# A change to a kernel

A Trainium2 kernel in raw Bass. Each change is traced through the code before it is run; then its result is given, and at the end why.

## The inputs

From the reference program:

~~~python
D_MODEL = 2048
BATCH = 1
SEQ = 256
DEPTH = 1
N_MIXERS = 2
N_HEADS = 16
HEAD_DIM = 128
N_KV_GROUPS = 4
HEADS_PER_GROUP = N_HEADS // N_KV_GROUPS
CMP_BLOCK = 32
CMP_STRIDE = 16
CMP_HIDDEN = 2 * HEAD_DIM
SEL_BLOCK = 64
SEL_TOPK = 16
WINDOW = 512
Q_BLOCK = 128
N_GATES = 3
KV_WIDTH = N_KV_GROUPS * HEAD_DIM
NSA_IN_COLS = N_HEADS * HEAD_DIM + 6 * KV_WIDTH + N_GATES * N_HEADS
REL_BUCKETS = 32
REL_MAX_DIST = 128
SSM_GROUP = 16
SSM_GROUPS = D_MODEL // SSM_GROUP
SSM_STATE = 64
D_FF = ((8 * D_MODEL + 2) // 3 + 255) // 256 * 256
N_NSA_LAYERS = (DEPTH + N_MIXERS - 1) // N_MIXERS
N_S5_LAYERS = DEPTH // N_MIXERS
RMS_EPS = 1e-6
NEG_INF = -1e30
FORCE_SCORE = 1e9
CHUNK = 64
MLSTM_HEADS = 8
MLSTM_WIDTH = D_MODEL
MLSTM_HEAD_DIM = MLSTM_WIDTH // MLSTM_HEADS
QK_CONV_WIDTH = 4
POOL_GROUPS = 4
POOL_WIDTH = D_MODEL // 2
POOL_GROUP_DIM = POOL_WIDTH // POOL_GROUPS
POOL_WINDOWS = (2, 4, 8, 16)
_drawn_inputs = setup_inputs
def setup_inputs(seed=0):
    out = dict(first_inputs(seed))
    for name, value in second_inputs(seed + 1).items():
        if name != "x":
            out[name + "_2"] = value
    return out
def setup_inputs(seed=0):
    import zlib
    import numpy as np
    out = dict(_drawn_inputs(seed))
    spreads = {}
    factors = {'mix_norm_g': 3.259,
     'cmp_pos_k': 7.917,
     'mlstm_i_bias_2': 64.0,
     'qk_conv_b_2': 8.0,
     'mlstm_norm_w_2': 3.088,
     'ffn_norm_g': 4.253,
     'cmp_pos_v': 2.715}
    for name, (base, spread) in spreads.items():
        noise = np.random.default_rng([zlib.crc32(name.encode()), seed]).standard_normal(out[name].shape)
        drawn = base * np.exp(spread * noise) if base else spread * noise
        out[name] = jnp.asarray(drawn.astype(out[name].dtype))
    for name, factor in factors.items():
        out[name] = (out[name] * factor).astype(out[name].dtype)
    return out
~~~

## The kernel

This version passes the check below. Parts that the changes do not touch are left out, as marked.

~~~python
import math
from contextlib import ExitStack, contextmanager
import numpy as np
import concourse.bass as bass
from concourse import mybir
F32 = mybir.dt.float32
F32R = mybir.dt.float32r
ACT = mybir.ActivationFunctionType
ALU = mybir.AluOpType
P = 128
S = 256
D = 2048
TT = S // P
KT = D // P
HEADS, GROUPS, DH = 16, 4, 128
HPG = HEADS // GROUPS
CB, CS = 32, 16
NC = (S - CB) // CS + 1
BUCKETS, MAX_DIST = 32, 128
FF = 5632
FKT = FF // P
CH = 2 * DH
MH, MD = 8, 256
# ... lines 24 to 27 left out
BLK, FT = 512, 4
HB, HT = BLK // 2, FT // 2
CC = 1024
NB = KT // 2
ND = FKT // 2
RING = 4
AHEAD = 3
NUP = FF // BLK
NML = 6 * NB
NMG = 3 * NB + NB // 2
# ... lines 38 to 40 left out
C_Q = C_VC + 4 * NB
C_OUT = C_Q + 4 * NB
C_UP = C_OUT + 4 * NB
C_DOWN = C_UP + 2 * NUP * NB
C_ML = C_DOWN + 4 * ND
C_MG = C_ML + 1 + 4 * NML
C_WO = C_MG + 4 * NMG
CHUNKS = C_WO + 4 * NB
# ... lines 49 to 61 stand in the diff
TRI = P + S
KC = 16
# ... lines 64 to 69 left out
MIX, FFN, FINAL, PRE = range(4)
WARM_UP = 14
ATT_SLOTS = 12
def real(gi, n):
    return n < HPG and (not isinstance(gi, int) or gi * HPG + n >= 0)
class Pos:
    def __init__(self, base, i=0, n=0):
        if isinstance(i, int):
            base, i, n = base + i * n, 0, 0
        assert n % RING == 0
        self.base, self.i, self.n = base, i, n
    def at(self, j):
        return self.base + j if self.n == 0 else self.i * self.n + (self.base + j)
    def slot(self, j):
        return (self.base + j) % RING
    def lap(self, j):
        lap = (self.base + j) // RING
        return lap if self.n == 0 else self.i * (self.n // RING) + lap
    def exists(self, j):
        return self.n != 0 or self.base + j < CHUNKS
    def after_first_lap(self, j):
        return self.n != 0 or self.base + j >= RING
class Chain:
    def __init__(self, engine, done):
        self.engine, self.done, self.start, self.k, self.i, self.per = engine, done, 0, 0, 0, 0
    def link(self, instruction):
        self.k += 1
        instruction.then_inc(self.done, 1)
        base = self.start + self.k
        self.engine.wait_ge(self.done, base if isinstance(self.i, int) else self.i * self.per + base)
# ... lines 100 to 108 left out
def program(nc, d):
    ctx = ExitStack()
    def sb(name, shape, dt=F32, scope=ctx):
        return scope.enter_context(nc.sbuf_tensor(name, shape, dt))
    def sem(name):
        return ctx.enter_context(nc.semaphore(name))
    raw = [sb(f"raw{n}", [P, CC]) for n in range(RING)]
    w_hl = [sb(f"w_hl{n}", [P, 2, CC], F32R) for n in range(RING)]
    x_hl = sb("x_hl", [P, KT, 2, S], F32R)
    h = sb("h", [P, KT, S])
    ident = sb("ident", [P, P])
    ones = sb("ones", [P, P])
    gains = sb("gains", [P, 4, KT])
    gain2 = sb("gain2", [P, KT])
    stat = sb("stat", [P, 2, S])
    sq = sb("sq", [P, FT, S])
    cross = sb("cross", [P, HT, S])
    rms = sb("rms", [P, 4, S + TT])
    rtmp = sb("rtmp", [P, S + TT])
# ... lines 128 to 152 left out
            o_hl = sb("o_hl", [P, HEADS, 2, S], F32R, scope=s1c)
# ... lines 154 to 165 left out
        f_hl = sb("f_hl", [P, FKT, 2, S], F32R, scope=s2)
        f_a = sb("f_a", [P, TT, BLK], scope=s2)
        f_b = sb("f_b", [P, TT, BLK], scope=s2)
        f_squares = f_a[:, :, :].rearrange("p t c -> p (t c)").rearrange("p (f s) -> p f s", f=FT)
    with ExitStack() as s3:
# ... lines 171 to 198 left out
        with ExitStack() as s3b:
            m_hl = sb("m_hl", [P, KT, 2, S], F32R, scope=s3b)
            m_a = sb("m_a", [P, TT, BLK], scope=s3b)
            m_b = sb("m_b", [P, TT, BLK], scope=s3b)
# ... lines 203 to 209 stand in the diff
        post_var = sb("post_var", [P, TT], scope=s4)
        post = sb("post", [P, TT], scope=s4)
# ... lines 212 to 215 left out
    sets = [ctx.enter_context(nc.psum_tensor(f"set{n}", [P, 2 * BLK], F32)) for n in range(2)]
    m_01 = ctx.enter_context(nc.psum_tensor("misc01", [P, 2 * BLK], F32))
# ... lines 218 to 220 left out
    hi_ready, lo_ready = sem("hi_ready"), sem("lo_ready")
    chunks_done = sem("chunks_done")
    taken = sem("taken")
# ... lines 224 to 229 left out
    xh_ready, x_ready = sem("xh_ready"), sem("x_ready")
    sq_ready, stats_ready, stats_sum = sem("sq_ready"), sem("stats_ready"), sem("stats_sum")
    var_ready, rms_ready = sem("var_ready"), sem("rms_ready")
# ... lines 233 to 239 left out
    pt_done, pt_ready, o_done, o_ready = sem("pt_done"), sem("pt_ready"), sem("o_done"), sem("o_ready")
    up_sig, ft_done, fh_ready, f_ready = sem("up_sig"), sem("ft_done"), sem("fh_ready"), sem("f_ready")
# ... lines 242 to 252 left out
    mn_var, mn_root, o_sig, zg_sig = sem("mn_var"), sem("mn_root"), sem("o_sig"), sem("zg_sig")
    yat_done = sem("yat_done")
    ya_made, yah_ready, ya_ready = sem("ya_made"), sem("yah_ready"), sem("ya_ready")
# ... lines 256 to 262 stand in the diff
    x_sq = [sq[:, :, :], q_t[:, :, :]] + [k_flat[:, n * FT * S:(n + 1) * FT * S].rearrange("p (a s) -> p a s", s=S) for n in range(2)]
    def sums(unit):
        both = sets[unit % 2][:, :].rearrange("p (f m s) -> p f m s", f=HT, m=2)
        return both[:, :, 0, :], both[:, :, 1, :]
    def row(n):
        return rms[:, n, 0:S]
    def rows(n, count=FT):
        return row(n).unsqueeze(1).to_broadcast([P, count, S])
    def col(n, t):
        return rms[:, n, S + t:S + t + 1]
    def flat(ap):
        return ap.rearrange("p a b -> p (a b)")
    def parts(at, j):
        w, whole = w_hl[at.slot(j)], raw[at.slot(j)][:, :]
        if at.n == 0 and at.at(j) in NARROW:
# ... lines 278 to 283 stand in the diff
    def up_set(b):
        return sets[(B_UP + b) % 2][:, :].rearrange("p (t c) -> p t c", t=TT)
# ... lines 286 to 288 left out
    def piece(tile, t, q):
        return tile[:, t, q * BLK:(q + 1) * BLK]
    def ml_block(i, b):
        if isinstance(i, int) and i == 0 and b == 0:
            return Pos(C_ML), B_ML
        return Pos(C_ML + 1 + b * NB, i, NML), B_ML + 1 + i * ML_PART + ML_UNITS[b]
# ... lines 295 to 321 left out
        for t, q, ready, count in ((0, 0, y_ready, 1), (0, 1, y_ready, 2), (0, 2, y2_ready, 1), (0, 3, y2_ready, 2),
                                   (1, 0, y_ready, 3), (1, 1, y_ready, 4), (1, 2, y2_ready, 3), (1, 3, y_ready, 5)):
# ... lines 324 to 327 left out
    def _(pool):
        own = Chain(pool, pool_own)
        g = nc.gpsimd
        for dst, name in ((rel[0:BUCKETS, :], "rel"), (ohd[:, :], "ohd")):
# ... lines 332 to 337 left out
        for dst, name in ((w2[:, :, :, :], "w2"), (pos[:, :, :], "pos"), (valid[:, :], "valid")):
# ... lines 339 to 349 left out
        def load_bias(gi):
            pool.dma_start(bias_g[:, :, :], bias[:, bass.ds(gi * HPG, HPG), :]).then_inc(bg_in, 16)
        def group(gi, first=False, last_group=False):
            for n in range(HPG):
# ... lines 354 to 364 left out
                for b, t, lo, w in ((1, 0, O_SEL, P), (1, 1, O_SEL + P, S), (2, 0, O_WIN, P), (2, 1, O_WIN + P, S)):
                    last = g.tensor_tensor(pr[:, lo:lo + w], pr[:, lo:lo + w],
# ... lines 367 to 372 stand in the diff
        group(0, first=True)
# ... lines 374 to 377 left out
        for dst, name in ((sel, "sel"), (causal, "causal"), (tri, "tri"), (g_bias[:, :], "g_bias"), (head_gain[:, :], "head_gain")):
            pool.dma_start(dst, d[name]).then_inc(decay_in, 16)
# ... lines 380 to 382 left out
        with pool.Fori(1, 4) as i:
            pool.wait_ge(cur_free, i)
# ... lines 385 to 394 stand in the diff
        a = nc.scalar.activation
        def split(at, j):
            if not at.exists(j):
                return
            act.wait_ge(raw_ready[at.slot(j)], (at.lap(j) + 1) * 16)
# ... lines 400 to 402 left out
            a(high, whole, ACT.Copy).then_inc(hi_ready, 1)
        def take_cross(done, unit, src, dst):
            act.wait_ge(chunks_done, done)
            if not isinstance(unit, int) or unit > 0:
                act.wait_ge(taken, unit)
            a(dst, src, ACT.Copy).then_inc(crossed, 1)
        def splits(at, count, extras=None, unit=None, the_set=0):
            for j in range(count):
                split(at, j + AHEAD)
                if unit is not None and j == count // 2:
                    take_cross(at.at(j), unit, sums(the_set)[1], cross[:, :, :])
                if extras and j in extras:
# ... lines 415 to 423 stand in the diff
        def square(dst, src, free, scale=1.0):
            if free is not None:
                act.wait_ge(stats_ready, free)
            return a(dst, src, ACT.Square, scale=scale)
        act.dma_start(gains[:, :, :], d["gains"]).then_inc(gains_in, 16)
# ... lines 429 to 480 left out
        def take_pt(gi, n):
# ... lines 482 to 488 left out
            a(prob_t[:, 1, :], m[3][:, 0:TRI], ACT.Copy).then_inc(pt_ready, 1)
# ... lines 490 to 499 left out
        def attentions(gi, slots=NB):
            return {s: lambda s=s: attention(gi, s) for s in range(slots)}
        splits(Pos(C_Q), NB, {0: lambda: hidden_gelu(1)}, B_Q, B_Q)
        splits(Pos(C_Q + NB), NB, attentions(0), B_Q + 2, B_Q)
# ... lines 504 to 525 stand in the diff
                act.wait_ge(rms_ready, 2)
# ... lines 527 to 529 left out
            splits(Pos(C_UP + NB, i, 2 * NB), NB)
# ... lines 531 to 548 stand in the diff
            last.then_inc(done, 1)
# ... lines 550 to 553 left out
        def ya_high(i):
            act.wait_ge(yat_done, i + 1)
            for f in range(FT):
                kt = i * FT + f
# ... lines 558 to 564 stand in the diff
                act.wait_ge(first_normed, 1)
            else:
                act.wait_ge(taken, ml_block(i, 0)[1] + 2)
# ... lines 568 to 575 left out
            def yb_high():
                act.wait_ge(yb_made, i + 1)
                a(yb_hl[:, bass.ds(i * 2, 2), 0, :], t2[:, 2:4, :], ACT.Copy).then_inc(ybh_ready, 1)
# ... lines 579 to 619 left out
        def merged_high(i):
            act.wait_ge(mgt_done, i + 1)
            a(m_hl[:, bass.ds(i * FT, FT), 0, :], by_features, ACT.Copy).then_inc(mh2_ready, 1)
# ... lines 623 to 632 left out
            splits(Pos(C_MG + 3 * NB, i, NMG), NB // 2)
# ... lines 634 to 644 stand in the diff
            elif t == 0:
# ... lines 646 to 652 left out
        def scale_out(t, q):
            a(piece(y_t, t, q), piece(y_t, t, q), ACT.Copy, scale=post[:, t:t + 1]).then_inc(y_scaled, 1)
        def post_root(t):
            act.wait_ge(post_var_ready, t + 1)
# ... lines 657 to 664 stand in the diff
        post_root(0)
# ... lines 666 to 675 left out
    def _(dve):
        own = Chain(dve, dve_own)
        v = nc.vector
        tt, stt = v.tensor_tensor, v.scalar_tensor_tensor
        def split(at, j):
# ... lines 681 to 684 left out
            tt(low, whole, high.bitcast(F32), ALU.subtract).then_inc(lo_ready, 1)
        def splits(at, count, extras=None, urgent=None, half=None):
            for j in range(count):
                if urgent and j in urgent:
                    urgent[j]()
                split(at, j + AHEAD)
                if half and j == count // 2:
                    dve.wait_ge(chunks_done, at.at(count // 2))
                    half()
                if extras and j in extras:
                    extras[j]()
            dve.wait_ge(chunks_done, at.at(count))
        def psum(number):
            return sets[number % 2][:, :].rearrange("p (f s) -> p f s", f=FT)
        def summed(dst, unit, the_set, no_cross):
            dve.wait_ge(crossed, unit + (1 - no_cross))
# ... lines 701 to 710 stand in the diff
            own.link(v.tensor_scalar(rtmp[:, 0:width], m[bank][:, 0:width], 1.0 / D, EPS, ALU.mult, ALU.add))
            v.reciprocal(rtmp[:, 0:width], rtmp[:, 0:width]).then_inc(var_ready, 1)
# ... lines 713 to 723 left out
        tt(w_hl[0][:, 1, BLK:], raw[0][:, BLK:], w_hl[0][:, 0, BLK:].bitcast(F32), ALU.subtract).then_inc(lo_ready, 1)
# ... lines 725 to 731 left out
        def add_squares(src, k, count, first):
            dve.wait_ge(sq_ready, count)
            own.link(tt(src[:, 0:2, :], src[:, 0:2, :], src[:, 2:4, :], ALU.add))
            if first:
                last = tt(stat[:, k, :], src[:, 0, :], src[:, 1, :], ALU.add)
            else:
                own.link(tt(src[:, 0, :], src[:, 0, :], src[:, 1, :], ALU.add))
                last = tt(stat[:, k, :], stat[:, k, :], src[:, 0, :], ALU.add)
            last.then_inc(stats_ready, 1)
        def take(unit, the_set, no_cross, dst, norm, scale=None):
# ... lines 742 to 746 left out
        def take_block(at, unit, the_set, no_cross, dst, norm, scale=None, free=None, **steps):
# ... lines 748 to 754 left out
        def take_tokens(number, dsts, norm, width=BLK):
# ... lines 756 to 901 left out
        def take_head(gi, n):
# ... lines 903 to 905 left out
            src = m[1][:, 0:S].rearrange(halves, t=TT)[:, :, ::-1]
# ... lines 907 to 909 left out
            tt(low, src, high.bitcast(F32), ALU.subtract).then_inc(o_ready, 1)
        def heads_out(gi, slots=NB):
            return {2 * n: lambda n=n: take_head(gi, n - 3) for n in range((slots + 1) // 2) if real(gi, n - 3)}
# ... lines 913 to 919 left out
        def softmaxes(gi, slots=NB):
            return {2 * n + 1: lambda n=n: softmax_step(gi, n) for n in range(slots // 2)}
        q_scale = DH ** -0.5
        take_block(Pos(C_Q), B_Q, B_Q, NO_CROSS_Q, q_t[:, :, ::-1], MIX, q_scale, extras={3: hidden, 6: compressed})
        take_block(Pos(C_Q + NB), B_Q + 2, B_Q, NO_CROSS_Q, q_t[:, :, ::-1], MIX, q_scale,
                   extras=heads_out(0), urgent=softmaxes(0))
# ... lines 926 to 961 stand in the diff
                dve.wait_ge(up_sig, i + 1)
# ... lines 963 to 966 left out
            dve.wait_ge(taken, i * 2 + (B_UP + 1))
            for t in range(TT):
                last = stt(f_b[:, t, :], up_set(1)[:, t, :], col(FFN, t), f_a[:, t, :], ALU.mult, ALU.mult)
            last.then_inc(taken, 1)
# ... lines 971 to 990 stand in the diff
            dve.wait_ge(zg_sig, i + 1)
            dve.wait_ge(o_sig, i + 1)
# ... lines 993 to 995 left out
        def ya_product(i):
            dve.wait_ge(taken, ml_block(i, 5)[1] + 1)
# ... lines 998 to 1006 left out
        def mlstm(i, first):
            at, number = ml_block(i, 0)
# ... lines 1009 to 1015 stand in the diff
                dve.wait_ge(rms_ready, 4)
                own.link(tt(rms[:, PRE, :], rms[:, PRE, :], rms[:, FINAL, :], ALU.mult))
                tt(t1[:, :, :], t1[:, :, :], rows(PRE), ALU.mult).then_inc(first_normed, 1)
                splits(Pos(C_ML + NB), 1)
                dve.wait_ge(crossed, B_ML + 3 - NO_CROSS_ML)
                own.link(tt(g_fm[:, :], sets[(B_ML + 2) % 2][0:2 * MH, 0:S], cross[0:2 * MH, 0, :], ALU.add))
                tt(g_fm[:, :], sets[(B_ML + 2) % 2][0:2 * MH, S:2 * S], g_fm[:, :], ALU.add).then_inc(taken, 1)
                dve.wait_ge(taken, B_ML + 3)
                tt(g_fm[:, :], g_fm[:, :], rms[0:2 * MH, PRE, 0:S], ALU.mult).then_inc(gates_normed, 1)
            else:
                splits(at, NB, {0: lambda: z_silu_tokens(i - 1), 1: lambda: ya_product(i - 1), 4: lambda: ya_low(i - 1)},
                       half=lambda: take(number, the_set, no_cross, t1[:, 0:2, :], PRE))
# ... lines 1028 to 1167 left out
        def merged_low(i):
            dve.wait_ge(mh2_ready, i + 1)
            kts = bass.ds(i * FT, FT)
            tt(m_hl[:, kts, 1, :], by_features, m_hl[:, kts, 0, :].bitcast(F32), ALU.subtract).then_inc(m_ready, 1)
        def merge(i, first):
# ... lines 1173 to 1182 left out
            tt(m_t[:, :, :], m_t[:, :, :], m_b[:, :, :], ALU.add).then_inc(mg_made, 1)
# ... lines 1184 to 1194 stand in the diff
               ALU.mult).then_inc(out_taken, 1)
# ... lines 1196 to 1201 left out
        def post_variance(t):
            dve.wait_ge(out_squared, 7 + t)
            own.link(stt(post_var[:, t:t + 1], post_sq[:, t, 3:4], 1.0 / D, post_part[:, t:t + 1], ALU.mult, ALU.add))
# ... lines 1205 to 1216 stand in the diff
        splits(last_block, NB - RING, takes_out(2) | {3: first_squares})
        for j in range(NB - RING, NB - AHEAD):
# ... lines 1219 to 1225 stand in the diff
        post_variance(1)
        dve.wait_ge(chunks_done, CHUNKS)
        take_out(3, 1)
        dve.wait_ge(post_ready, 2)
# ... lines 1230 to 1237 stand in the diff
        def await_set(number):
            if isinstance(number, int):
                if number > 1:
# ... lines 1241 to 1258 stand in the diff
            for k, kt in enumerate(kts):
                for t in range(TT):
                    o = out[:, t * BLK:(t + 1) * BLK]
                    c = slice(k * BLK, (k + 1) * BLK)
                    x = slice(t * P, (t + 1) * P)
                    mm(o, hl[:, kt, 0, x], w[:, 0, c], start=first and k == 0, stop=False, skip_group_check=True)
                    mm(o, hl[:, kt, 0, x], w[:, 1, c], start=False, stop=False, skip_group_check=True)
                    last = mm(o, hl[:, kt, 1, x], w[:, 0, c], start=False, stop=True, skip_group_check=True)
            return last
# ... lines 1268 to 1303 left out
        def unit(at, j0, number, the_set, n, ready, hl, emit, steps, first_wait=None):
# ... lines 1305 to 1314 left out
        def gemm_tokens(at, the_set, n=NB, ready=None, hl=x_hl, steps=None):
            for j in range(n):
                kts = (2 * j, 2 * j + 1)
                chunk(at, j, ready(kts[1]) if ready else None, lambda: block_tokens(at, j, sets[the_set % 2], hl, kts, j == 0))
                if steps and j in steps:
                    steps[j]()
        def gemm(at, number, the_set, n=NB, ready=None, hl=x_hl, emit=(unit_features, unit_features), steps=None,
                 first_wait=None):
            for half in range(2):
                unit(at, half * (n // 2), number + half, the_set + half, n // 2, ready if half == 0 else None, hl,
                     emit[half], steps, first_wait if half == 0 else None)
# ... lines 1326 to 1341 left out
        def stats(k, bank, count):
            pe.wait_ge(stats_ready, count)
            mm(m[bank][:, 0:S], ones[:, :], stat[:, k, :], start=True, stop=True)
            for t in range(TT):
                last = mm(m[bank][:, S + t:S + t + 1], stat[:, k, t * P:(t + 1) * P], ones[:, 0:1], start=True, stop=True)
            last.then_inc(stats_sum, 1)
# ... lines 1348 to 1462 left out
        def attentions(gi, slots=NB):
            return {s: lambda s=s: attention(gi, s) for s in range(slots)}
        gemm(Pos(C_Q), B_Q, B_Q, steps={2: hidden, 5: compressed}, first_wait=(taken, B_VC + 1))
# ... lines 1466 to 1470 left out
        await_set(B_OUT)
        at, slot = Pos(C_OUT), 0
        for block_no, j0, count in ((0, 0, 6), (1, 0, 6), (0, 6, 2), (1, 6, 2)):
            for j in range(j0, j0 + count):
                kts = (2 * j, 2 * j + 1)
# ... lines 1476 to 1513 stand in the diff
            pe.wait_ge(mpt_ready, i * 2 + 2)
            pe.wait_ge(yb_made, i + 1)
            back_by_features(hn, yat_done)
# ... lines 1517 to 1526 stand in the diff
            def gate_inputs():
# ... lines 1528 to 1604 left out
        def merged_by_features(i):
            pe.wait_ge(mg_made, i + 1)
            if not (isinstance(i, int) and i == 0):
                pe.wait_ge(m_ready, i)
            back_by_features(m_t, mgt_done)
        def merge(i, first):
            for b, (n, hl, ready) in enumerate((
                    (NB, x_hl, None), (NB, x_hl, None), (NB, ya_hl, lambda kt: (ya_ready, kt // FT + 1)),
                    (NB // 2, yb_hl, lambda kt: (yb_ready, kt // 2 + 1)))):
                if first and b == 0:
                    pe.wait_ge(o_sig, 4)
# ... lines 1616 to 1619 left out
                steps = None
                if b == 0:
                    steps = {2: lambda: ya_by_features(3)} if first else {1: lambda: merged_by_features(i - 1)}
                gemm_tokens(Pos(C_MG + b * NB, i, NMG), B_MG + b, n, ready, hl, steps)
# ... lines 1624 to 1640 stand in the diff
            else:
# ... lines 1642 to 1644 left out
            for j in range(NB if n < 3 else NB - RING):
                kts = (2 * j, 2 * j + 1)
                wait = (m_ready, kts[1] // FT + 1) if n == 0 else None
# ... lines 1648 to 1655 stand in the diff
        last.then_inc(half_out, 1)
# ... lines 1657 to 1687 left out
def blocks(w):
    k, n = w.shape
    return w.reshape(k // (2 * P), 2, P, n // BLK, BLK).transpose(3, 0, 2, 1, 4).reshape(n // BLK, k // (2 * P), P, CC)
def halves(w):
    k, n = w.shape
    return w.reshape(k // (4 * P), 4, P, n // BLK, 2, HB).transpose(3, 4, 0, 2, 1, 5).reshape(n // BLK, k // (2 * P), P, CC)
def lay_out(a):
# ... lines 1695 to 1700 left out
    first = halves(part[0])[0].reshape(2, NB // 2, P, CC).transpose(1, 0, 2, 3).reshape(NB, P, CC)
    stream = [first] + [halves(part[n])[0] for n in (1, 2, 4)]
# ... lines 1703 to 1706 left out
    stream.append(gate_chunk(w_in[:, kvw + 6 * k_width:]))
    for n, name in ((3, "cmp_w1_k"), (5, "cmp_w1_v")):
# ... lines 1709 to 1721 stand in the diff
    for name, width in (("q", D), ("k", D), ("v", D), ("o", D), ("z", D), ("gates", 2 * MH), ("u", len(POOLS) * PG),
                        ("zb", len(POOLS) * PG), ("ga", D), ("gb", D)):
# ... lines 1724 to 1739 left out
    cur = np.concatenate([
        conv.transpose(2, 4, 1, 3, 0).reshape(4, P, 2 * FT * 5),
        a["pool_scale_2"][0].reshape(4, 2, P).transpose(0, 2, 1),
        a["pool_w_2"][0].reshape(4, 2, P, PG).transpose(0, 2, 1, 3).reshape(4, P, 2 * PG),
        head,
# ... lines 1745 to 1754 stand in the diff
        "g_bias": np.broadcast_to(np.concatenate([a["mlstm_i_bias_2"][0], a["mlstm_f_bias_2"][0]]), (P, 2 * MH)),
# ... lines 1756 to 1769 left out
~~~

## The check

Each version is built for the chip and then run in the instruction-level simulator with its race detector on. The run must end, and the outputs must be finite and agree with the reference within bounds. A version can fail by a data race, a semaphore race, a deadlock, NaN or inf, wrong values, a read of memory that it has not written, or a refusal by the build. The simulator fills memory that was never written with NaN and refuses most reads of bytes that still belong to an earlier tile.

## Change 1, to the kernel above

~~~diff
--- before.py
+++ after.py
@@ -49,13 +49,13 @@
 NARROW = (C_G1, C_ML + NB)
 B_KV, B_G1, B_VC, B_Q = 0, 8, 9, 13
 B_OUT = B_Q + 2 * GROUPS
-B_UP = B_OUT + 6
+B_UP = B_OUT + 4
 B_DOWN = B_UP + 2 * NUP
-B_ML = B_DOWN + 8
+B_ML = B_DOWN + 4
 ML_UNITS, ML_PART = (0, 2, 4, 6, 7, 8), 9
 B_MG = B_ML + 1 + 4 * ML_PART
 B_WO = B_MG + 4 * 2
-NO_CROSS_Q, NO_CROSS_ML = 2, 16 + 2 * NUP
+NO_CROSS_Q, NO_CROSS_ML = 2, 10 + 2 * NUP
 LOW = 64
 PART, PARTS, HALF_ROWS = 16, 3, 64
 STACK = HALF_ROWS + PARTS * PART
@@ -203,7 +203,7 @@
             m_t = sb("m_t", [P, TT, BLK], scope=s3b)
     with ExitStack() as s4:
         y_t = sb("y_t", [P, TT, D], scope=s4)
-        h_t = sb("h_t", [P, TT, 2, BLK], scope=s4)
+        gain_row = sb("gain_row", [P, D], scope=s4)
         post_row = sb("post_row", [P, D], scope=s4)
         post_sq = sb("post_sq", [P, TT, 4], scope=s4)
         post_part = sb("post_part", [P, TT], scope=s4)
@@ -256,7 +256,8 @@
     ga_sig, gb_sig, mg_made, mgt_done, mh2_ready, m_ready = (
         sem("ga_sig"), sem("gb_sig"), sem("mg_made"), sem("mgt_done"), sem("mh2_ready"), sem("m_ready"))
     post_in, half_out, out_taken, out_squared = sem("post_in"), sem("half_out"), sem("out_taken"), sem("out_squared")
-    first_out_ready, ht_done, ht_taken = sem("first_out_ready"), sem("ht_done"), sem("ht_taken")
+    first_out_ready, rows_copied = sem("first_out_ready"), sem("rows_copied")
+    rows_in, hf_done = sem("rows_in"), sem("hf_done")
     post_var_ready, post_ready, y_scaled = sem("post_var_ready"), sem("post_ready"), sem("y_scaled")
     y_ready, y2_ready, y_out = sem("y_ready"), sem("y2_ready"), sem("y_out")
     k_flat = k_all[:, :, :].rearrange("p g k -> p (g k)")
@@ -278,6 +279,9 @@
             both = w[:, :, :].rearrange("p a c -> p (a c)").rearrange("p (k a c) -> p k a c", k=KT, a=2)
             return both[:, :, 0, :], both[:, :, 1, :], whole.rearrange("p (k c) -> p k c", k=KT)
         return w[:, 0, :], w[:, 1, :], whole
+    h_rows = h[:, :, :].rearrange("p k s -> p (k s)").rearrange("p (t d) -> p t d", t=TT)
+    def row_block(n):
+        return h_rows[:, :, n * BLK:(n + 1) * BLK]
     by_features = m_01[:, :].rearrange("p (f s) -> p f s", f=FT)
     def merge_set(b):
         return sets[(B_MG + b) % 2]
@@ -367,6 +371,9 @@
                                            sh[:, b, t:t + 1].to_broadcast([P, w]), ALU.mult)
                 last.then_inc(probs_ready, 1)
         pool.wait_ge(taken, B_Q)
+        pool.wait_ge(x_ready, KT)
+        pool.wait_ge(sq_ready, 4)
+        pool.dma_start(h_rows, d["x_rows"]).then_inc(rows_in, 16)
         pool.wait_ge(kvc_ready, 1)
         load_bias(0)
         g.memset(prob_ct[:, :].bitcast(F32), 0.0)
@@ -385,10 +392,11 @@
             g.tensor_copy(dec[:, :, :], decay[:, bass.ds(i * 2, 2), :]).then_inc(dec_ready, 1)
             pool.dma_start(cur[:, :], d["cur"][i]).then_inc(cur_in, 16)
         pool.wait_ge(chunks_done, C_WO)
-        pool.dma_start(post_row[:, :], bass.AP(tensor=d["post"].tensor, offset=0, ap=[[0, P], [1, D]])).then_inc(post_in, 16)
+        for dst, name in ((gain_row, "final"), (post_row, "post")):
+            pool.dma_start(dst[:, :], bass.AP(tensor=d[name].tensor, offset=0, ap=[[0, P], [1, D]])).then_inc(post_in, 16)
         for n, (t, q) in enumerate(((0, 2), (0, 3), (1, 2))):
             pool.wait_ge(y_scaled, n + 1)
-            g.tensor_tensor(piece(y_t, t, q), piece(y_t, t, q), h_t[:, t, q - 2, :], ALU.add).then_inc(y2_ready, 1)
+            g.tensor_tensor(piece(y_t, t, q), piece(y_t, t, q), piece(h_rows, t, q), ALU.add).then_inc(y2_ready, 1)
     @block.scalar
     def _(act):
         own = Chain(act, act_own)
@@ -415,9 +423,13 @@
                     extras[j]()
             if unit is not None:
                 take_cross(at.at(count), unit + 1, sums(the_set + 1)[1], cross[:, :, :])
-        def operand(kt, n):
+        def operand(kt, n, src=None):
             gain = gain2[:, kt] if n is None else gains[:, n, kt]
-            a(x_hl[:, kt, 0, :], h[:, kt, :], ACT.Copy, scale=gain).then_inc(xh_ready, 1)
+            a(x_hl[:, kt, 0, :], h[:, kt, :] if src is None else src, ACT.Copy, scale=gain).then_inc(xh_ready, 1)
+        def block_operand(n, gain, count):
+            act.wait_ge(hf_done, count)
+            for f in range(FT):
+                operand(bass.ds(n * FT + f, 1), gain, by_features[:, f:f + 1, :])
         def root(n, count):
             act.wait_ge(var_ready, count)
             a(rms[:, n, :], rtmp[:, :], ACT.Sqrt).then_inc(rms_ready, 1)
@@ -504,22 +516,21 @@
         with act.Fori(1, GROUPS - 1) as gi:
             splits(Pos(C_Q + NB, gi, NB), NB, attentions(gi), gi * 2 + (B_Q + 2), B_Q)
         def out_operand(n):
-            for f in range(FT):
-                act.wait_ge(taken, n * 2 + B_OUT if n else B_OUT + 1)
-                operand(bass.ds(n * FT + f, 1), FFN)
+            block_operand(n, FFN, n + 1)
         def out_square(n):
-            square(sq[:, :, :], h[:, bass.ds(n * FT, FT), :], n + 1).then_inc(sq_ready, 1)
-        splits(Pos(C_OUT), 2 * NB, attentions(3, ATT_SLOTS + 1) | {15: lambda: out_operand(0)})
-        splits(Pos(C_OUT + 2 * NB), NB, {0: lambda: out_square(0), 1: lambda: out_operand(1), 4: lambda: out_square(1)})
-        splits(Pos(C_OUT + 3 * NB), NB, {1: lambda: out_operand(2), 3: lambda: out_square(2)})
-        out_operand(3)
-        out_square(3)
+            act.wait_ge(x_ready, KT + FT * (n + 1))
+            square(sq[:, :, :], by_features, n + 1).then_inc(sq_ready, 1)
+        splits(Pos(C_OUT), 2 * NB, attentions(3, ATT_SLOTS + 1))
+        splits(Pos(C_OUT + 2 * NB), NB, {0: lambda: out_operand(0), 2: lambda: out_square(0), 4: lambda: out_operand(1),
+                                         6: lambda: out_square(1)})
+        splits(Pos(C_OUT + 3 * NB), NB, {2: lambda: out_operand(2), 4: lambda: out_square(2)})
         def up_high(i):
             act.wait_ge(ft_done, i + 1)
             a(f_hl[:, bass.ds(i * FT, FT), 0, :], by_features, ACT.Copy).then_inc(fh_ready, 1)
         def up(i, first):
             at = Pos(C_UP, i, 2 * NB)
-            splits(at, NB, {5: lambda: root(FFN, 2)} if first else {2: lambda: up_high(i - 1)})
+            splits(at, NB, {2: lambda: out_operand(3), 3: lambda: out_square(3), 6: lambda: root(FFN, 2)} if first else
+                   {2: lambda: up_high(i - 1)})
             act.wait_ge(chunks_done, at.at(NB))
             act.wait_ge(taken, i * 2 + B_UP)
             if first:
@@ -531,18 +542,18 @@
         up(0, True)
         with act.Fori(1, NUP) as i:
             up(i, False)
-        for i in range(2):
-            for b in range(2):
-                splits(Pos(C_DOWN + b * ND, i, 2 * ND), ND, {2: lambda: up_high(NUP - 1)} if i == b == 0 else None)
-                act.wait_ge(taken, i * 4 + (B_DOWN + 2 * b + 2))
-                for f in range(FT):
-                    operand(bass.ds(i * (2 * FT) + (b * FT + f), 1), None)
-                free = i * 4 + (5 + 2 * b)
-                square(sq[:, :, :], h[:, bass.ds(i * (2 * FT) + b * FT, FT), :], free).then_inc(sq_ready, 1)
-                for f in range(FT):
-                    kt = bass.ds(i * (2 * FT) + (b * FT + f), 1)
-                    last = square(f_squares[:, f, :], h[:, kt, :], None, gains[:, FINAL, kt])
-                last.then_inc(sq_ready, 1)
+        def down_operand(n):
+            block_operand(n, None, 4 + n + 1)
+        def down_squares(n):
+            act.wait_ge(x_ready, 2 * KT + FT * (n + 1))
+            square(sq[:, :, :], by_features, 5 + 2 * n).then_inc(sq_ready, 1)
+            for f in range(FT):
+                kt = n * FT + f
+                last = square(f_squares[:, f, :], by_features[:, f, :], None, gains[:, FINAL, kt:kt + 1])
+            last.then_inc(sq_ready, 1)
+        for n in range(4):
+            splits(Pos(C_DOWN + n * ND), ND, {2: lambda: up_high(NUP - 1)} if n == 0 else
+                   {2: lambda n=n: down_operand(n - 1), 4: lambda n=n: down_squares(n - 1)})
         def token_sigmoid(i, b, dst, done):
             for t in range(TT):
                 last = a(dst[:, t, :], by_tokens(i, b)[:, t, :], ACT.Sigmoid, scale=col(PRE, t))
@@ -558,7 +569,7 @@
                 last = a(ya_hl[:, kt, 0, :], by_features[:, f, :], ACT.Copy, scale=head_gain[:, kt:kt + 1])
             last.then_inc(yah_ready, 1)
         def mlstm(i, first):
-            splits(ml_block(i, 0)[0], NB, {6: lambda: root(FINAL, 3)} if first else
+            splits(ml_block(i, 0)[0], NB, {1: lambda: down_operand(3), 2: lambda: down_squares(3), 6: lambda: root(FINAL, 3)} if first else
                    {0: lambda: zg_sigmoid(i - 1), 3: lambda: ya_high(i - 1)}, ml_block(i, 0)[1], ml_set(i, 0))
             if first:
                 root(PRE, 4)
@@ -634,11 +645,9 @@
         merge(0, True)
         with act.Fori(1, 4) as i:
             merge(i, False)
-        def take_rows(n):
-            act.wait_ge(ht_done, n + 1)
-            for t in range(TT):
-                last = a(h_t[:, t, n, :], m[2 * t + n][:, :], ACT.Copy)
-            last.then_inc(ht_taken, 1)
+        def copy_rows(t, q):
+            act.wait_ge(first_out_ready, t * 2 + q + 1)
+            a(m[2 * t + q][:, :], piece(h_rows, t, q), ACT.Copy).then_inc(rows_copied, 1)
         def square_out(n, t):
             if n < 3:
                 act.wait_ge(chunks_done, C_WO + (n + 1) * NB)
@@ -657,8 +666,8 @@
             a(post[:, t:t + 1], post_var[:, t:t + 1], ACT.Sqrt).then_inc(post_ready, 1)
         def squares_out(n):
             return {t: lambda t=t: square_out(n, t) for t in range(TT)}
-        splits(Pos(C_WO), NB, {2: lambda: merged_high(3), 5: lambda: take_rows(0), 7: lambda: take_rows(1)})
-        splits(Pos(C_WO + NB), NB, squares_out(0))
+        splits(Pos(C_WO), NB, {2: lambda: merged_high(3)})
+        splits(Pos(C_WO + NB), NB, squares_out(0) | {3 + 2 * t + q: lambda t=t, q=q: copy_rows(t, q) for t in range(TT) for q in range(2)})
         splits(Pos(C_WO + 2 * NB), NB, squares_out(1))
         splits(Pos(C_WO + 3 * NB), NB, squares_out(2) | {2: lambda: a(stat[:, 0, 0:1], ones[:, 0:1], ACT.Sqrt)})
         square_out(3, 0)
@@ -701,10 +710,10 @@
             return tt(dst, sums(the_set)[0], cross[:, :, :], ALU.add)
         def halves(dst):
             return [dst[:, h * HT:(h + 1) * HT, :] for h in range(2)]
-        def operand(kt, n, count):
+        def operand(kt, n, count, src=None):
             gain = gain2[:, kt] if n is None else gains[:, n, kt]
             dve.wait_ge(xh_ready, count)
-            stt(x_hl[:, kt, 1, :], h[:, kt, :], gain, x_hl[:, kt, 0, :].bitcast(F32),
+            stt(x_hl[:, kt, 1, :], h[:, kt, :] if src is None else src, gain, x_hl[:, kt, 0, :].bitcast(F32),
                 ALU.mult, ALU.subtract).then_inc(x_ready, 1)
         def variance(count, bank=0, width=S + TT):
             dve.wait_ge(stats_sum, count)
@@ -926,36 +935,35 @@
         with own.loop(1, GROUPS - 1, 5 * HPG + 2) as gi:
             take_block(Pos(C_Q + NB, gi, NB), gi * 2 + (B_Q + 2), B_Q, NO_CROSS_Q, q_t[:, :, ::-1], MIX, q_scale,
                        extras=heads_out(gi), urgent=softmaxes(gi))
-        def add_to_h(number, kts):
-            own.link(tt(h[:, kts, :], sums(number)[0], h[:, kts, :], ALU.add))
-            tt(h[:, kts, :], sums(number)[1], h[:, kts, :], ALU.add).then_inc(taken, 1)
-        def out_operands(n, count):
-            dve.wait_ge(taken, count)
+        def add_rows(unit, n):
+            dst = row_block(n)
+            tt(dst, sets[unit % 2][:, :].rearrange("p (t c) -> p t c", t=TT), dst, ALU.add).then_inc(taken, 1)
+        def block_operands(n, gain, count):
             for f in range(FT):
-                operand(bass.ds(n * FT + f, 1), FFN, n * FT + (KT + f + 1))
+                operand(bass.ds(n * FT + f, 1), gain, count + FT, by_features[:, f:f + 1, :])
         def out_block(n):
-            kts = bass.ds(n * FT, FT)
-            tt(h[:, kts, :], psum(B_OUT + n), h[:, kts, :], ALU.add).then_inc(taken, 1)
+            add_rows(B_OUT + n, n)
+        def out_operands(n):
+            block_operands(n, FFN, KT + n * FT)
         def first_out():
+            dve.wait_ge(rows_in, 16)
             dve.wait_ge(chunks_done, C_OUT + 14)
             out_block(0)
         def h_squares(n):
             return lambda: add_squares(sq, 0, n + 5, n == 0)
-        splits(Pos(C_OUT), 2 * NB, heads_out(3, ATT_SLOTS + 1) | {14: first_out, 15: lambda: out_operands(0, B_OUT + 1)},
-               softmaxes(3, ATT_SLOTS))
-        for n, extras in ((2, {0: lambda: out_block(1), 1: lambda: out_operands(1, B_OUT + 2), 2: h_squares(0), 5: h_squares(1)}),
-                          (3, {1: lambda: out_operands(2, B_OUT + 4), 5: h_squares(2)})):
-            unit = B_OUT + 2 * n - 2
-            splits(Pos(C_OUT + n * NB), NB, extras,
-                   half=lambda n=n, unit=unit: add_to_h(unit, bass.ds(n * FT, HT)))
-            add_to_h(unit + 1, bass.ds(n * FT + HT, HT))
-        out_operands(3, B_OUT + 6)
+        splits(Pos(C_OUT), 2 * NB, heads_out(3, ATT_SLOTS + 1) | {14: first_out}, softmaxes(3, ATT_SLOTS))
+        out_block(1)
+        splits(Pos(C_OUT + 2 * NB), NB, {1: lambda: out_operands(0), 3: h_squares(0), 5: lambda: out_operands(1), 7: h_squares(1)})
+        out_block(2)
+        splits(Pos(C_OUT + 3 * NB), NB, {3: lambda: out_operands(2), 5: h_squares(2)})
+        out_block(3)
         def up_low(i):
             dve.wait_ge(fh_ready, i + 1)
             kts = bass.ds(i * FT, FT)
             tt(f_hl[:, kts, 1, :], by_features, f_hl[:, kts, 0, :].bitcast(F32), ALU.subtract).then_inc(f_ready, 1)
         def up(i, first):
-            splits(Pos(C_UP, i, 2 * NB), NB, {1: h_squares(3), 4: lambda: variance(2)} if first else {3: lambda: up_low(i - 1)})
+            splits(Pos(C_UP, i, 2 * NB), NB, {2: lambda: out_operands(3), 4: h_squares(3), 5: lambda: variance(2, 2)} if first else
+                   {3: lambda: up_low(i - 1)})
             if first:
                 dve.wait_ge(rms_ready, 2)
             def gated():
@@ -971,20 +979,19 @@
         up(0, True)
         with own.loop(1, NUP, 0) as i:
             up(i, False)
-        def final_squares(j):
-            return {2: lambda: add_squares(sq, 0, 9 + 2 * j, j == 0), 3: lambda: add_squares(f_squares, 1, 10 + 2 * j, j == 0)}
-        for j in range(4):
-            unit = B_DOWN + 2 * j
-            splits(Pos(C_DOWN + j * ND), ND, final_squares(j - 1) if j else {3: lambda: up_low(NUP - 1)},
-                   half=lambda unit=unit, j=j: add_to_h(unit, bass.ds(j * FT, HT)))
-            add_to_h(unit + 1, bass.ds(j * FT + HT, HT))
-            dve.wait_ge(taken, unit + 2)
-            for f in range(FT):
-                operand(bass.ds(j * FT + f, 1), None, 2 * KT + j * FT + f + 1)
+        def down_operands(n):
+            block_operands(n, None, 2 * KT + n * FT)
+        def final_squares(j, first):
+            return {first: lambda: add_squares(sq, 0, 9 + 2 * j, j == 0),
+                    first + 1: lambda: add_squares(f_squares, 1, 10 + 2 * j, j == 0)}
+        for n in range(4):
+            splits(Pos(C_DOWN + n * ND), ND, {3: lambda n=n: down_operands(n - 1)} | final_squares(n - 1, 5) if n else
+                   {3: lambda: up_low(NUP - 1)})
+            add_rows(B_DOWN + n, n)
         def second_variance():
             dve.wait_ge(rms_ready, 3)
             own.link(tt(rtmp[:, :], rms[:, FINAL, :], rms[:, FINAL, :], ALU.mult))
-            own.link(tt(rtmp[:, :], rtmp[:, :], m[1][:, 0:S + TT], ALU.mult))
+            own.link(tt(rtmp[:, :], rtmp[:, :], m[3][:, 0:S + TT], ALU.mult))
             own.link(v.tensor_scalar(rtmp[:, :], rtmp[:, :], 1.0 / D, EPS, ALU.mult, ALU.add))
             v.reciprocal(rtmp[:, :], rtmp[:, :]).then_inc(var_ready, 1)
         def z_silu_tokens(i):
@@ -1009,7 +1016,7 @@
             the_set = ml_set(i, 0)
             no_cross = NO_CROSS_ML + 3 * i
             if first:
-                splits(at, NB, final_squares(3) | {6: lambda: variance(4), 7: second_variance}, half=lambda: summed(
+                splits(at, NB, {1: lambda: down_operands(3)} | final_squares(3, 3) | {6: lambda: variance(4, 2), 7: second_variance}, half=lambda: summed(
                     t1[:, 0:2, :], number, the_set, NO_CROSS_ML).then_inc(taken, 1))
                 summed(t1[:, 2:4, :], number + 1, the_set + 1, NO_CROSS_ML).then_inc(taken, 1)
                 dve.wait_ge(taken, number + 2)
@@ -1184,11 +1191,9 @@
         merge(0, True)
         with own.loop(1, 4, 0) as i:
             merge(i, False)
-        def first_layer_out(j):
-            for kt in (2 * j + KT // 2, 2 * j + KT // 2 + 1):
-                kt %= KT
-                last = stt(h[:, kt, :], h[:, kt, :], gains[:, FINAL, kt:kt + 1], row(FINAL), ALU.mult, ALU.mult)
-            last.then_inc(first_out_ready, 1)
+        def first_layer_out(t, q):
+            stt(piece(h_rows, t, q), piece(h_rows, t, q), col(FINAL, t), gain_row[:, q * BLK:(q + 1) * BLK],
+                ALU.mult, ALU.mult).then_inc(first_out_ready, 1)
         def take_out(n, t):
             dve.wait_ge(out_squared, 2 * n + t + 1)
             tt(piece(y_t, t, n), sets[(B_WO + n) % 2][:, t * BLK:(t + 1) * BLK], post_row[:, n * BLK:(n + 1) * BLK],
@@ -1205,12 +1210,11 @@
             v.reciprocal(post_var[:, t:t + 1], post_var[:, t:t + 1]).then_inc(post_var_ready, 1)
         def finish(t, q, rows):
             stt(piece(y_t, t, q), piece(y_t, t, q), post[:, t:t + 1], rows, ALU.mult, ALU.add).then_inc(y_ready, 1)
-        def first_rows(j):
-            if j == 3:
-                merged_low(3)
-            first_layer_out(j)
-        splits(Pos(C_WO), NB, {j: lambda j=j: first_rows(j) for j in range(NB)})
-        dve.wait_ge(post_in, 16)
+        def first_rows(n):
+            dve.wait_ge(post_in, 32)
+            for t, q in (((0, 0), (0, 1)), ((1, 0), (1, 1)), ((0, 2), (0, 3)), ((1, 2), (1, 3)))[n]:
+                first_layer_out(t, q)
+        splits(Pos(C_WO), NB, {3: lambda: merged_low(3)} | {4 + n: lambda n=n: first_rows(n) for n in range(4)})
         splits(Pos(C_WO + NB), NB, takes_out(0))
         splits(Pos(C_WO + 2 * NB), NB, takes_out(1))
         last_block = Pos(C_WO + 3 * NB)
@@ -1219,7 +1223,7 @@
             split(last_block, j + AHEAD)
         post_variance(0)
         take_out(3, 0)
-        dve.wait_ge(ht_done, 4)
+        dve.wait_ge(rows_copied, 4)
         dve.wait_ge(post_ready, 1)
         finish(0, 0, m[0][:, :])
         finish(0, 1, m[1][:, :])
@@ -1230,8 +1234,8 @@
         dve.wait_ge(out_taken, 2 * 4)
         finish(1, 0, m[2][:, :])
         finish(1, 1, m[3][:, :])
-        dve.wait_ge(ht_taken, 2)
-        finish(1, 3, h_t[:, 1, 1, :])
+        dve.wait_ge(first_out_ready, 8)
+        finish(1, 3, piece(h_rows, 1, 3))
     @block.tensor
     def _(pe):
         mm = nc.tensor.matmul
@@ -1241,18 +1245,6 @@
                     pe.wait_ge(taken, number - 1)
             else:
                 pe.wait_ge(taken, number - 1)
-        def block_features(at, j, out, hl, kts, first):
-            pe.wait_ge(lo_ready, at.at(j) + 1)
-            w = w_hl[at.slot(j)]
-            for k, kt in enumerate(kts):
-                for f in range(FT):
-                    c = slice(k * BLK + f * P, k * BLK + (f + 1) * P)
-                    o = out[:, f * S:(f + 1) * S]
-                    starts = first and k == 0 and f % 2 == 0
-                    mm(o, w[:, 0, c], hl[:, kt, 0, :], start=starts, stop=False, skip_group_check=True)
-                    mm(o, w[:, 0, c], hl[:, kt, 1, :], start=False, stop=False, skip_group_check=True)
-                    last = mm(o, w[:, 1, c], hl[:, kt, 0, :], start=False, stop=True, skip_group_check=True)
-            return last
         def block_tokens(at, j, out, hl, kts, first):
             pe.wait_ge(lo_ready, at.at(j) + 1)
             w = w_hl[at.slot(j)]
@@ -1476,38 +1468,58 @@
                 if (block_no, j) == (1, 0):
                     await_set(B_OUT + 1)
                 chunk(at, slot, heads_ready(kts[1]),
-                      lambda: block_features(at, slot, sets[(B_OUT + block_no) % 2], o_hl, kts, j == 0))
+                      lambda: block_tokens(at, slot, sets[(B_OUT + block_no) % 2], o_hl, kts, j == 0))
                 if slot < ATT_SLOTS:
                     attention(3, slot)
                 slot += 1
-        for n in (2, 3):
-            gemm(Pos(C_OUT, n, NB), B_OUT + 2 * n - 2, B_OUT, hl=o_hl)
         def back_by_features(src, done):
             for f in range(FT):
                 for t in range(TT):
                     last = nc.tensor.transpose(by_features[:, f, t * P:(t + 1) * P], src[:, t, f * P:(f + 1) * P], ident[:, :])
             last.then_inc(done, 1)
+        def rows_by_features(unit, count):
+            pe.wait_ge(taken, unit + 1)
+            return back_by_features(row_block(count % 4), hf_done)
+        def out_by_features(n):
+            if n == 0:
+                pe.wait_ge(o_ready, HEADS)
+            else:
+                pe.wait_ge(x_ready, KT + FT * n)
+                pe.wait_ge(sq_ready, 4 + n)
+            rows_by_features(B_OUT + n, n)
+        out_by_features(0)
+        await_set(B_OUT + 2)
+        gemm_tokens(Pos(C_OUT + 2 * NB), B_OUT + 2, hl=o_hl, steps={3: lambda: out_by_features(1)})
+        await_set(B_OUT + 3)
+        gemm_tokens(Pos(C_OUT + 3 * NB), B_OUT + 3, hl=o_hl, steps={1: lambda: out_by_features(2)})
         def up_by_features(i):
             pe.wait_ge(taken, i * 2 + (B_UP + 2))
             if isinstance(i, int) and i == 0:
-                pe.wait_ge(var_ready, 2)
+                pe.wait_ge(x_ready, 2 * KT)
+                pe.wait_ge(sq_ready, 8)
             else:
                 pe.wait_ge(f_ready, i)
             back_by_features(f_b, ft_done)
         def up(i, first):
             await_set(i * 2 + B_UP)
             gemm_tokens(Pos(C_UP, i, 2 * NB), B_UP, ready=operand_ready(KT) if first else None,
-                        steps={3: lambda: stats(0, 0, 5)} if first else {1: lambda: up_by_features(i - 1)})
+                        steps={1: lambda: out_by_features(3), 4: lambda: stats(0, 2, 5)} if first else {1: lambda: up_by_features(i - 1)})
             await_set(i * 2 + (B_UP + 1))
             gemm_tokens(Pos(C_UP + NB, i, 2 * NB), B_UP + 1)
         up(0, True)
         with pe.Fori(1, NUP) as i:
             up(i, False)
-        for i in range(2):
-            for b in range(2):
-                gemm(Pos(C_DOWN + b * ND, i, 2 * ND), i * 4 + (B_DOWN + 2 * b), B_DOWN, n=ND, hl=f_hl,
-                     ready=(lambda kt: (f_ready, kt // FT + 1)) if b == 0 else None,
-                     steps={1: lambda: up_by_features(NUP - 1)} if i == b == 0 else None)
+        def down_by_features(n):
+            if n == 0:
+                pe.wait_ge(f_ready, NUP)
+            else:
+                pe.wait_ge(x_ready, 2 * KT + FT * n)
+                pe.wait_ge(sq_ready, 8 + 2 * n)
+            rows_by_features(B_DOWN + n, 4 + n)
+        for n in range(4):
+            await_set(B_DOWN + n)
+            gemm_tokens(Pos(C_DOWN + n * ND), B_DOWN + n, ND, (lambda kt: (f_ready, kt // FT + 1)) if n == 0 else None, f_hl,
+                        {1: (lambda: up_by_features(NUP - 1)) if n == 0 else (lambda n=n: down_by_features(n - 1))})
         def ya_by_features(i):
             pe.wait_ge(ya_made, i + 1)
             pe.wait_ge(mp_ready, i * 2 + 2)
@@ -1517,10 +1529,10 @@
         def mlstm(i, first):
             at, number = ml_block(i, 0)
             def norms():
-                stats(0, 0, 13)
-                stats(1, 1, 13)
+                stats(0, 2, 13)
+                stats(1, 3, 13)
             gemm(at, number, ml_set(i, 0), ready=operand_ready(2 * KT) if first else None,
-                 steps={5: norms} if first else {2: lambda: ya_by_features(i - 1)}, first_wait=None if first else (o_sig, i))
+                 steps={0: lambda: down_by_features(3), 5: norms} if first else {2: lambda: ya_by_features(i - 1)}, first_wait=None if first else (o_sig, i))
             if first:
                 await_set(B_ML + 2)
                 narrow(Pos(C_ML + NB), sets[(B_ML + 2) % 2])
@@ -1624,17 +1636,6 @@
         merge(0, True)
         with pe.Fori(1, 4) as i:
             merge(i, False)
-        def rows_by_tokens(n):
-            pe.wait_ge(first_out_ready, 2 * n + 2)
-            if n < 2:
-                pe.wait_ge(m_ready, 4)
-            if n >= 2:
-                pe.wait_ge(ht_taken, n - 1)
-            for t in range(TT):
-                for f in range(FT):
-                    kt = (n * FT + f + KT // 2) % KT
-                    last = nc.tensor.transpose(m[2 * t + n % 2][:, f * P:(f + 1) * P], h[:, kt, t * P:(t + 1) * P], ident[:, :])
-            last.then_inc(ht_done, 1)
         for n in range(4):
             if n < 2:
                 pe.wait_ge(taken, B_WO - 1 + n)
@@ -1648,8 +1649,6 @@
                 chunk(at, j, wait, lambda: block_tokens(at, j, out, m_hl, kts, j == 0))
                 if n * NB + j == 1:
                     merged_by_features(3)
-                if n * NB + j in (4, 6, 8, 10):
-                    rows_by_tokens((n * NB + j - 4) // 2)
         for j in range(NB - RING, NB):
             pe.wait_ge(lo_ready, at.at(j) + 1)
             last = half_tokens(at, j, out, m_hl, (2 * j, 2 * j + 1), 0, j == NB - 1)
@@ -1709,13 +1708,13 @@
         compress = a[name][0].reshape(NB, 4, P, CH).transpose(0, 2, 1, 3).reshape(NB, P, CC)
         stream.append(np.stack([blocks(part[n])[0], compress], axis=1).reshape(2 * NB, P, CC))
     stream += list(halves(w_in[:, :kvw]))
-    o = blocks(a["nsa_w_out"][0][:, :2 * BLK])
-    stream += [o[0][:6], o[1][:6], o[0][6:], o[1][6:], *halves(a["nsa_w_out"][0][:, 2 * BLK:])]
+    o = blocks(a["nsa_w_out"][0])
+    stream += [o[0][:6], o[1][:6], o[0][6:], o[1][6:], o[2], o[3]]
     up = a["ffn_w_in"][0]
     gate_part, value_part = blocks(up[:, :FF]), blocks(up[:, FF:])
     for j in range(NUP):
         stream += [gate_part[j], value_part[j]]
-    stream += list(halves(a["ffn_w_out"][0]))
+    stream += list(blocks(a["ffn_w_out"][0]))
     w2 = a["w_in_2"][0]
     at = 0
     cols = {}
@@ -1745,10 +1744,12 @@
     ], axis=2)
     return {
         "x": a["x"][0].T.reshape(KT, P, S).transpose(1, 0, 2),
+        "x_rows": a["x"][0].reshape(TT, P, D).transpose(1, 0, 2),
         "weights": np.concatenate(stream, axis=0),
         "gains": np.stack([vec(a["mix_norm_g"][0]), vec(a["ffn_norm_g"][0]), vec(a["final_norm_g"]),
                            vec(a["norm_pre_w_2"][0])], axis=1),
         "post": a["norm_post_w_2"][0].reshape(1, D),
+        "final": a["final_norm_g"].reshape(1, D),
         "rel": a["rel_bias"],
         "w2": np.stack([a["cmp_w2_k"][0].reshape(2, P, DH), a["cmp_w2_v"][0].reshape(2, P, DH)]).transpose(2, 0, 1, 3),
         "pos": np.stack([a["cmp_pos_k"][0].T, a["cmp_pos_v"][0].T], axis=1),
~~~

### Trace

1. Hunks in order.
   - Unit counts: out takes 4 units, down takes 4, and `NO_CROSS_ML` becomes `10 + 2 * NUP`.
   - `gain_row [P, D]` replaces `h_t [P, TT, 2, BLK]`.
   - `ht_done` and `ht_taken` go; `rows_copied`, `rows_in` and `hf_done` come.
   - `h_rows` and `row_block` are views of `h`.
   - Pool: a DMA of `x_rows` over `h`, a second `post_in` DMA, and adds that read `h_rows`.
   - ACT: operands and squares read `by_features` (misc banks 0 and 1); `copy_rows` writes `m[0..3]`.
   - DVE: `add_rows`, `block_operands`, variances from `m[2]` and `m[3]`, and a token-major `first_layer_out`.
   - PE: `out_by_features`, `down_by_features`, `block_tokens` for out and down; `rows_by_tokens` goes.
   - Host: `blocks` for both weights, plus `x_rows` and `final`.

2. Sizes and counts. `h_t` held 2*2*512 = 2048 floats and `gain_row` holds 2048, so s4 does not grow. `h` has 16*256 = 4096 floats and `h_rows` has 2*2048, the same. Units without a cross half: before Q 2, out 4, up 2*NUP, down 4, total 10 + 2*NUP, which agrees. `blocks(nsa_w_out)` gives 4 by 8 chunks = 32 = 4*NB, ordered 6+6+2+2+8+8. `blocks(ffn_w_out)` gives 4*22 = 4*ND. `B_ML` drops by 6, so set parity is kept.

3. Does the `x_rows` DMA overwrite feature-major `h` too early? Pool waits `x_ready` >= KT, so all 16 low operands are done, and each waited on its high operand. It also waits `sq_ready` >= 4, the first phase's four squares (`h_squares(0)` expects 5). The printed readers of `h` are covered. Token t*P+p lies at `[p, t, :]` in `x_rows`, as `block_tokens` puts out rows. DVE waits `rows_in` 16 before its first add.

4. Out units. Block 0 covers slots 0–5, 12 and 13; `first_out` waits `C_OUT + 14`. `out_block(1)` follows the end wait for 16 chunks. `await_set(B_OUT+2)` needs `taken` B_OUT+1, and unit 3 needs B_OUT+2; each names the earlier owner of the same set. `tt(dst, set, dst)` has one PSUM input, as the Trainium skill's PSUM page demands of VectorE.

5. Can ACT and DVE touch `by_features` together? The same page says two engines reading one bank and quadrant collide. ACT waits `hf_done` n+1 and does four operands. DVE waits `xh_ready` at `count + FT`: for n=0, KT+4, so all four are finished. ACT's square waits `x_ready` KT+4, after DVE's reads. PE's transpose n=1 waits `x_ready` KT+4 and `sq_ready` 5. Middle n=2: KT+8 and 6. The handover is strict.

6. Does this handover deadlock?
   - Block 2: PE finishes chunk 3, then waits `sq_ready` 5. ACT reaches its square at j=2 after splitting chunk 5, whose slot needs chunk 1 done. DVE's operand step is at j=1.
   - ACT j=4 needs chunk 3 done, then `hf_done` 2. DVE j=5 answers, then ACT j=6. `square` wants `stats_ready` 2, which DVE's j=3 gives.
   - Block 3: PE's step 1 waits `taken` B_OUT+3, `x_ready` KT+8 and `sq_ready` 6, all issued in the preceding block.
   - Up: step 1 issues transpose 3 after chunk 1. ACT j=2 needs two chunks done. Chunk 6 needs KT+14, supplied by DVE j=2.
   - `stats(0, 2, 5)` after chunk 4 needs DVE j=4, which needs chunk 3 done. No cycle appears.

7. `up_by_features(i - 1)` inside the loop may carry a non-int i, so its new int branch might not be emitted. Could it overwrite banks 0 and 1 early? It also waits `taken` at B_UP+2 for the first trip. DVE issues that after `out_operands(3)` and after `h_squares(3)`, which waited `sq_ready` 8. That wait covers ACT's last read, so the overwrite is ordered either way.

8. Down. `down_by_features(0)` waits `f_ready` NUP, closing `up_low(10)`, and `taken` B_DOWN+1. Counts 4..7 taken mod 4 give row blocks 0..3. ACT waits `hf_done` 5..8. Square n waits `stats_ready` 5+2n: one first-phase increment, four FFN, two per earlier block. The `x_ready` counts 2*KT+4(n+1) match 16+16 before. `f_squares` lies on `f_a`, whose last gated DVE read precedes the operands that ACT waits for.

9. First ML block. PE chunk 0 covers kts 0–3, needing 2*KT+4; its step 0 then waits 2*KT+12 and `sq_ready` 14, given by down block 3. ACT j=1 needs chunk 0 done, DVE j=1 completes 2*KT+16, ACT j=2 squares, and DVE j=3 and 4 bring `stats_ready` to 13. PE's `norms` after chunk 5 gets 13. That wait also puts later PE writes to banks 0 and 1 behind every reader. Later uses of `m[2]` and `m[3]` in the recurrent part are left out.

10. Final rows. Pool starts both DMAs after `chunks_done` C_WO and DVE waits `post_in` 32, their full sum. Which s3 tile lies under `gain_row` is left out; it is written earlier in time than `h_t` was. The finished merge chunks waited on `ya_ready` and `yb_ready`, so the branch work is ordered first, and m_hl cannot lie there if `y_t` and `post_row` around it are safe; no printed line shows a live tile.

11. `first_layer_out` increments run (0,0),(0,1),(1,0),(1,1), then the q=2,3 pieces. `copy_rows` waits 1, 2, 3, 4 in exactly that order. Its ACT writes to banks 0 and 1 follow DVE's `merged_low(3)` at j=3, because the rows start at j=4. Output is fp32, legal in PSUM. Extras 0,1 and 3–6 have no colliding key. DVE's finishes wait `rows_copied` 4.

12. Does Pool read `h_rows` (0,2), (0,3), (1,2) before DVE's fifth to seventh row steps? Pool waits `y_scaled`, with no direct `first_out_ready` wait. ACT scales with `post`, made by `post_root`, which waits `post_var_ready`. DVE produces that in `post_variance`, after all eight row steps in its strict FIFO, with linked waits on its own completions in between. The indirect chain covers all three pieces. The (1,3) piece waits `first_out_ready` 8 directly.

13. Values: `col(FINAL, t)` times `gain_row` is the old gain times `row(FINAL)`, per token; the host sends `final_norm_g`. Removed names have no printed use left.

14. No printed line leads to a failure. The riskiest access is the three-engine sharing of misc banks 0 and 1, closed by the waits on `xh_ready`, `x_ready` and `sq_ready` at full counts. What remains uncertain is the tile under `gain_row` and the later users of `m[2]` and `m[3]`. The forecast is a pass.

Verdict before the run: it passes the check (chance of passing: 79 in 100).

### Result

The version passed the check. It also gave the right result on a Trainium2 chip.

## Why change 1 passed

A near version failed with a data race:

~~~text
PsumBankConflict: PSUM bank conflict (core 0): DVE READ(misc01) and the earlier Activation READ(misc01) both use PSUM bank 4, partitions 0-31, and nothing orders them: the earlier instruction is Activation instruction #331 and engine DVE is only synchronized with Activation instructions through #330.
Prior Instruction I-954 : ACT Activation wait:S[stats_ready]>=1 out=[dt.float32@sq_set:[[1024, 128], [1, 1024]]] in=[dt.float32@misc01_set:[[1024, 128], [1, 1024]], 0, 1, 0] func=ActivationFunctionType.Square  update:S[sq_ready]++1
[cut]
~~~

From that version to this one (the hunks that bear on the fault; 6 others are left out):

~~~diff
--- before.py
+++ after.py
@@ -519,9 +519,10 @@
             block_operand(n, FFN, n + 1)
         def out_square(n):
+            act.wait_ge(x_ready, KT + FT * (n + 1))
             square(sq[:, :, :], by_features, n + 1).then_inc(sq_ready, 1)
         splits(Pos(C_OUT), 2 * NB, attentions(3, ATT_SLOTS + 1))
-        splits(Pos(C_OUT + 2 * NB), NB, {0: lambda: out_operand(0), 1: lambda: out_square(0), 3: lambda: out_operand(1),
-                                         4: lambda: out_square(1)})
-        splits(Pos(C_OUT + 3 * NB), NB, {2: lambda: out_operand(2), 3: lambda: out_square(2)})
+        splits(Pos(C_OUT + 2 * NB), NB, {0: lambda: out_operand(0), 2: lambda: out_square(0), 4: lambda: out_operand(1),
+                                         6: lambda: out_square(1)})
+        splits(Pos(C_OUT + 3 * NB), NB, {2: lambda: out_operand(2), 4: lambda: out_square(2)})
         def up_high(i):
             act.wait_ge(ft_done, i + 1)
@@ -545,4 +546,5 @@
             block_operand(n, None, 4 + n + 1)
         def down_squares(n):
+            act.wait_ge(x_ready, 2 * KT + FT * (n + 1))
             square(sq[:, :, :], by_features, 5 + 2 * n).then_inc(sq_ready, 1)
             for f in range(FT):
@@ -939,5 +941,5 @@
         def block_operands(n, gain, count):
             for f in range(FT):
-                operand(bass.ds(n * FT + f, 1), gain, count + f + 1, by_features[:, f:f + 1, :])
+                operand(bass.ds(n * FT + f, 1), gain, count + FT, by_features[:, f:f + 1, :])
         def out_block(n):
             add_rows(B_OUT + n, n)
~~~

The easiest place to break was `by_features`, the view of `misc01` that PE now fills and that ACT and DVE both read.

The deciding rule is in the message and in the Trainium skill's PSUM page: two engines may not touch one bank and quadrant at once, read against read included.

In the near version `out_square` had no wait on `x_ready`, and a DVE operand waited only for `count + f + 1`. The earlier access named is ACT's Square with `S[stats_ready]>=1`, which fits `out_square(0)`. DVE was synchronized only through #330, one short of that #331. The DVE reader is cut from the message; it is likely an `stt` of `out_operands(0)`.

Here `act.wait_ge(x_ready, KT + FT * (n + 1))` holds the square until DVE's four reads have finished. `down_squares` has the same wait with `2 * KT`.

The other direction is closed by `count + FT`: DVE starts only after all four ACT operand reads. With `count + f + 1`, DVE's operand f could read beside ACT's operand f+1 (not run alone).

PE refills the banks only after `x_ready` and `sq_ready` reach full counts. The check and the chip run both came out right.

The trace in hindsight. The forecast was right. Step 5 decided it: ACT's four operands, then DVE at KT+4, then the square after `x_ready` KT+4, then PE after `sq_ready` 5. That is the handover the near version lacked. Steps 6, 8 and 9 recount correctly, from KT+14 to 2*KT+12, `sq_ready` 14 and `stats_ready` 13.

Step 10 rested on left-out lines and on a guess about what lies under `gain_row`; step 9 left the later users of `m[2]` and `m[3]` open. The pass settles both doubts for this version in the simulator, and the chip gave the right result.

To carry over. When a change makes ACT and DVE both read one PSUM bank, check that each hands the bank over by a wait on the other's full count, reads against reads included. Check also that the refilling PE waits for the last reader of each.
